# A change to a kernel

A Trainium2 kernel in Tile. Each change is traced through the code before it is run; then its result is given, and at the end why.

## The inputs

From the reference program:

~~~python
D_MODEL = 2048
BATCH = 1
SEQ = 256
DEPTH = 1
CONV_WIDTH = D_MODEL // 2
CONV_K = 3
HEAD_DIM = 128
ATTN_WIDTH = D_MODEL // 2
N_HEADS = ATTN_WIDTH // HEAD_DIM
D_FF = 4 * D_MODEL
BLOCK_Q = 128
EPS = 1e-6
SPLIT_SIZES = (CONV_WIDTH, CONV_WIDTH, CONV_WIDTH,
               ATTN_WIDTH, ATTN_WIDTH, ATTN_WIDTH,
               N_HEADS, D_MODEL, D_MODEL)
IN_COLS = sum(SPLIT_SIZES)
SPLIT_POINTS = tuple(int(v) for v in np.cumsum(SPLIT_SIZES)[:-1])
ATTN_WIDTH_2 = D_MODEL // 2
ATTN_HEAD_DIM = 128
N_ATTN_HEADS = ATTN_WIDTH_2 // ATTN_HEAD_DIM
SSM_WIDTH = D_MODEL - ATTN_WIDTH_2
SSM_HEAD_DIM = 64
N_SSM_HEADS = SSM_WIDTH // SSM_HEAD_DIM
N_SSM_GROUPS = 2
SSM_HEADS_PER_GROUP = N_SSM_HEADS // N_SSM_GROUPS
D_STATE = 128
SSM_CONV = 4
SSM_CHUNK = 256
SSM_CONV_CH = SSM_WIDTH + 2 * N_SSM_GROUPS * D_STATE
MOBA_BLOCK = 256
MOBA_TOPK = 3
MOBA_Q_CHUNK = 32
REL_BUCKETS = 32
REL_MAX_DIST = 128
FFN_DIM = 5632
FFN_CONV = 3
_drawn_inputs = setup_inputs
def setup_inputs(seed=0):
    out = dict(first_inputs(seed))
    for name, value in second_inputs(seed + 1).items():
        if name != "x":
            out[name + "_2"] = value
    return out
def setup_inputs(seed=0):
    import zlib
    import numpy as np
    out = dict(_drawn_inputs(seed))
    spreads = {}
    factors = {'g_mix': 2.786,
     'b_gate': 8.0,
     'g_mlp': 3.231,
     'g_final': 2.797,
     'b_ada_2': 3.964,
     'norm_mix_g_2': 3.108,
     'rel_bias_2': 3.818,
     'attn_norm_g_2': 5.19,
     'conv_ssm_b_2': 32.357,
     'd_skip_2': 196.433,
     'ssm_norm_g_2': 5.956,
     'norm_ffn_g_2': 3.938,
     'conv_ffn_b_2': 21.662}
    for name, (base, spread) in spreads.items():
        noise = np.random.default_rng([zlib.crc32(name.encode()), seed]).standard_normal(out[name].shape)
        drawn = base * np.exp(spread * noise) if base else spread * noise
        out[name] = __import__('jax').numpy.asarray(drawn.astype(out[name].dtype))
    for name, factor in factors.items():
        out[name] = (out[name] * factor).astype(out[name].dtype)
    return out
~~~

## The kernel

This version passes the check below. Parts that the changes do not touch are left out, as marked.

~~~python
from contextlib import ExitStack
import concourse.bass as bass
import concourse.tile as tile
from concourse import mybir
from concourse._compat import with_exitstack
F32 = mybir.dt.float32
FR = mybir.dt.float32r
AF = mybir.ActivationFunctionType
OP = mybir.AluOpType
AX = mybir.AxisListType
P = 128
S = 256
D = 2048
KT = D // P
EPS = 1e-6
# ... lines 16 to 18 left out
N_UP = 22
VEC = {}
_o = 0
for _n, _w in (("g_mix", 16), ("b_gate", 32), ("conv_w", 24), ("g_mlp", 16), ("b_ada", 96),
# ... lines 23 to 27 left out
NVEC = _o
@with_exitstack
def body(ctx: ExitStack, tc: tile.TileContext, x_d, vec_d, con_d, rel_d, relc_d, gfin_d, c_d, fg_d,
         wf_d, wdt_d, win_d, wco_d, wao_d, wmix_d, wff1_d, wff2_d, wada_d, win2_d, wout_d, wup_d,
         wdn_d, rscr, xscr, out):
    nc = tc.nc
    V, A, T, G = nc.vector, nc.scalar, nc.tensor, nc.gpsimd
    cp = ctx.enter_context(tc.tile_pool(name="cp", bufs=1))
    wp = ctx.enter_context(tc.tile_pool(name="wp", bufs=3))
    sb = ctx.enter_context(tc.tile_pool(name="sb", bufs=1))
    tp = ctx.enter_context(tc.tile_pool(name="tp", bufs=2))
    acc = ctx.enter_context(tc.tile_pool(name="acc", bufs=2, space=bass.MemoryType.PSUM))
    smp = ctx.enter_context(tc.tile_pool(name="smp", bufs=4, space=bass.MemoryType.PSUM))
    def bank(name):
        return smp.tile([P, 512], F32, tag="sm", name=name)
    def q4(shape, name, dt=F32):
        return sb.tile(shape, dt, tag="q4", bufs=6, name=name)
    def a8(name, dt=FR):
        return sb.tile([P, 8, S], dt, tag="a8", bufs=2, name=name)
    def r8(name, shape=(P, D)):
        return sb.tile(list(shape), F32, tag="r8", bufs=2, name=name)
    def act_tiles(name):
        hs = [sb.tile([P, 4, S], FR, tag="actH", bufs=4, name=f"{name}H{i}") for i in range(4)]
        ls = [sb.tile([P, 4, S], FR, tag="actL", bufs=4, name=f"{name}L{i}") for i in range(4)]
        return [(hs[i][:, k, :], ls[i][:, k, :]) for i in range(4) for k in range(4)]
    def act_chunk(name, i):
# ... lines 54 to 69 stand in the diff
    ones = con[:, 256:384]
    slow = con[:, 512:640]
    cmask = con[:, 640:1024]
# ... lines 73 to 79 stand in the diff
    mod = cp.tile([P, 96], F32, name="mod")
    def ada():
        i = n_ada[0]
        n_ada[0] += 1
        w = wp.tile([P, D], F32, tag="wraw", name=f"wada{i}")
# ... lines 85 to 154 stand in the diff
        G.tensor_tensor(dst, dst, mhalf[:, :w], op=OP.pow)
    def bcast_tok(r, name, square_too=False):
# ... lines 157 to 163 stand in the diff
        o = r8(name)
        for b in range(4):
            ps = bank(f"{name}p{b}")
            for k in range(4):
                i = 4 * b + k
                T.transpose(ps[:, k * P:(k + 1) * P], cols[:, i:i + 1].to_broadcast([P, P]), ident)
            A.activation(o[:, b * 512:(b + 1) * 512], ps, AF.Copy)
        return o
    def two(bc):
        return bc[:, None, :].to_broadcast([P, 2, S])
# ... lines 174 to 180 stand in the diff
    def t_chunk(src, i, gname, acts):
        h, l = act_chunk(gname, i)
        for b in range(2):
            ps = bank(f"tr{gname}{i}{b}")
            for k in range(2):
                kt = 4 * i + 2 * b + k
                for t in range(2):
                    T.transpose(ps[:, k * S + t * P:k * S + (t + 1) * P],
                                src[:, t, kt * P:(kt + 1) * P], ident)
            for k in range(2):
                kk = 2 * b + k
                kt = 4 * i + kk
                A.activation(h[:, kk, :], ps[:, k * S:(k + 1) * S], AF.Copy, scale=vc(gname, kt))
                V.scalar_tensor_tensor(l[:, kk, :], ps[:, k * S:(k + 1) * S], vc(gname, kt),
                                       h[:, kk, :].bitcast(F32), op0=OP.mult, op1=OP.subtract)
        acts.extend((h[:, k, :], l[:, k, :]) for k in range(4))
# ... lines 197 to 215 stand in the diff
                    tt = tp.tile([P, S], F32, tag="t1k", bufs=6, name="nt")
                    A.activation(h[:, kk, :], ps[:, k * S:(k + 1) * S], AF.Identity,
                                 bias=bv[:, kt:kt + 1], scale=av[:, kt:kt + 1])
                    V.tensor_scalar(tt, ps[:, k * S:(k + 1) * S], av[:, kt:kt + 1],
                                    bv[:, kt:kt + 1], op0=OP.mult, op1=OP.add)
                    V.tensor_tensor(l[:, kk, :], tt, h[:, kk, :].bitcast(F32), op=OP.subtract)
            acts.extend((h[:, k, :], l[:, k, :]) for k in range(4))
        return acts
    def log1p_exp_neg_abs(xt, n, name):
        e = cp.tile([P, n], F32, name=name + "e")
        V.scalar_tensor_tensor(e, xt, -1.0, xt, op0=OP.mult, op1=OP.max)
        A.activation(e, e, AF.Exp, scale=-1.0)
        s = cp.tile([P, n], F32, name=name + "s")
        V.tensor_scalar(s, e, 2.0, None, op0=OP.add)
        V.reciprocal(s, s)
        V.tensor_tensor(s, s, e, op=OP.mult)
        z = cp.tile([P, n], F32, name=name + "z")
        V.tensor_tensor(z, s, s, op=OP.mult)
        p = cp.tile([P, n], F32, name=name + "p")
        V.tensor_scalar(p, z, 1.0 / 17.0, None, op0=OP.mult)
        for d in (15, 13, 11, 9, 7, 5, 3):
            V.scalar_tensor_tensor(p, p, 1.0 / d, z, op0=OP.add, op1=OP.mult)
        V.tensor_scalar(s, s, 2.0, None, op0=OP.mult)
        V.scalar_tensor_tensor(p, p, 1.0, s, op0=OP.add, op1=OP.mult)
        return p
    def head(h, qT, kT, vt, hl, bias):
        sp = bank(f"s{h}")
        q, k = qT[:, hl, :], kT[:, hl, :]
        mm(sp[:, 0:P], q[:, 0:P], k[:, 0:P], True, bias is not None)
        mm(sp[:, P:3 * P], q[:, P:S], k, False, bias is not None)
        s = tp.tile([P, 384], F32, tag="t15", bufs=4, name="s_sb")
        if bias is None:
            sel = ident[0:8, h:h + 1].to_broadcast([8, P])
            mm(sp[:, 0:P], sel, negc[0:8, 0:P], False, True)
            mm(sp[:, P:3 * P], sel, negc[0:8, :], False, True)
            V.scalar_tensor_tensor(s[:, 0:P], sp[:, 0:P], cum[:, h:h + 1], cmask[:, 0:P],
                                   op0=OP.add, op1=OP.add)
            V.scalar_tensor_tensor(s[:, P:3 * P], sp[:, P:3 * P], cum[:, 8 + h:9 + h],
                                   cmask[:, P:3 * P], op0=OP.add, op1=OP.add)
        else:
            V.tensor_tensor(s[:, 0:P], sp[:, 0:P], bias[:, h, P:S], op=OP.add)
            V.tensor_tensor(s[:, P:3 * P], sp[:, P:3 * P], bias[:, h, :], op=OP.add)
        st = tp.tile([P, 6], F32, tag="st", bufs=4, name="st")
        for i, sl in enumerate((slice(0, P), slice(P, 3 * P))):
            V.tensor_reduce(st[:, i:i + 1], s[:, sl], axis=AX.X, op=OP.max, negate=True)
            A.activation(s[:, sl], s[:, sl], AF.Exp, bias=st[:, i:i + 1],
                         accum_out=st[:, 2 + i:3 + i])
        V.reciprocal(st[:, 4:6], st[:, 2:4])
        for i, sl in enumerate((slice(0, P), slice(P, 3 * P))):
            V.tensor_scalar(s[:, sl], s[:, sl], st[:, 4 + i:5 + i], None, op0=OP.mult)
        pp = bank(f"pt{h}")
        for i in range(3):
            T.transpose(pp[:, i * P:(i + 1) * P], s[:, i * P:(i + 1) * P], ident)
        pT = tp.tile([P, 384], F32, tag="t15", bufs=4, name="pT")
        A.activation(pT, pp[:, 0:384], AF.Copy)
        o = bank(f"o{h}")
# ... lines 272 to 278 stand in the diff
            ss_chunk(x_t[:, t, n * 512:(n + 1) * 512], ss0, t, n)
# ... lines 280 to 291 stand in the diff
    for t in range(2):
        V.scalar_tensor_tensor(fx[:, 8 * t:8 * t + 8], fps[:, 8 * t:8 * t + 8], rs0[:, t:t + 1], bf,
                               op0=OP.mult, op1=OP.add)
    flp = log1p_exp_neg_abs(fx, 16, "f")
    V.scalar_tensor_tensor(flp, fx, 0.0, flp, op0=OP.min, op1=OP.subtract)
    cps = bank("cps")
    mm(cps[:, 0:8], utri, flp[:, 0:8], True, True)
    mm(cps[:, 8:16], utri, flp[:, 8:16], False, False)
    mm(cps[:, 8:16], ones, flp[:, 0:8], False, True)
    cum = cp.tile([P, 16], F32, name="cum")
    A.activation(cum, cps[:, 0:16], AF.Copy)
    ncp = bank("ncp")
    for t in range(2):
# ... lines 305 to 352 stand in the diff
        ps = bblock(win_d, 6 + j, h1, f"q{j}")
        qT = q4([P, 4, S], f"qT{j}")
        for b in range(2):
            V.scalar_tensor_tensor(qT[:, 2 * b:2 * b + 2, :], pv(ps, b), SCALE, two(rbc),
                                   op0=OP.mult, op1=OP.mult)
        ps = bblock(win_d, 8 + j, h1, f"k{j}")
        kT = q4([P, 4, S], f"kT{j}")
        for b in range(2):
            V.tensor_tensor(kT[:, 2 * b:2 * b + 2, :], pv(ps, b), two(rbc), op=OP.mult)
# ... lines 362 to 368 stand in the diff
            A.activation(ath[:, h, :], o, AF.Copy)
            V.tensor_tensor(atl[:, h, :], o, ath[:, h, :].bitcast(F32), op=OP.subtract)
    at = [(ath[:, k, :], atl[:, k, :]) for k in range(8)]
    mg = []
    mgt = []
    gas = {}
    def attn_out(j):
        ps = bblock(wao_d, j, at, f"ao{j}")
        g = gas.pop(j)
        for b in range(2):
            sl = slice(4 * j + 2 * b, 4 * j + 2 * b + 2)
            gb = g[:, 2 * b:2 * b + 2, :]
            V.tensor_tensor(gb, pv(ps, b), gb, op=OP.mult)
            V.tensor_tensor(merged[:, sl, :], merged[:, sl, :], gb, op=OP.add)
    gas[0] = gate(16, 16, "ga0")
    gas[1] = gate(17, 20, "ga1")
    attn_out(0)
    gas[2] = gate(18, 24, "ga2")
    attn_out(1)
    gas[3] = gate(19, 28, "ga3")
    attn_out(2)
    attn_out(3)
    for j in range(4):
        h, l = act_chunk("mg", j)
        for b in range(2):
# ... lines 394 to 400 stand in the diff
    for n in range(4):
        cs = slice(n * 512, (n + 1) * 512)
        xr = q4([P, 2, 512], f"xr{n}")
# ... lines 404 to 410 stand in the diff
    V.tensor_reduce(rs1, ss1, axis=AX.X, op=OP.add)
    pow_rstd(rs1, rs1, 1.0 / D)
    rbm = bcast_tok(rs1, "rbm")
    gf_bc = r8("gf_bc")
    A.dma_start(gf_bc, gfin_d.partition_broadcast(P))
    ssa = cp.tile([P, 2, 4], F32, name="ssa")
    ssb = cp.tile([P, 2, 4], F32, name="ssb")
    xsv = xscr.rearrange("(t p) d -> p t d", p=P)
    def ff1(j):
        ps = bblock(wff1_d, j, h2, f"ff1_{j}")
        uh = q4([P, 4, S], f"uh{j}", FR)
# ... lines 422 to 428 stand in the diff
        return [(uh[:, k, :], ul[:, k, :]) for k in range(4)]
# ... lines 430 to 438 stand in the diff
                    ss_chunk(x1[:, t, cs], ssb, t, n)
            if last:
                A.dma_start(xsv[:, :, cs], x1[:, :, cs])
    us = {0: ff1(0), 1: ff1(1), 2: ff1(2)}
    for c in range(N_FF // 2):
        ff2(c, us.pop(2 * c) + us.pop(2 * c + 1), c == N_FF // 2 - 1)
        for j in (2 * c + 3, 2 * c + 4):
            if j < N_FF:
                us[j] = ff1(j)
    while n_ada[0] < 96:
        ada()
    V.tensor_tensor(mod, mod, vec[:, VEC["b_ada"]:VEC["b_ada"] + 96], op=OP.add)
    am = cp.tile([P, 16], F32, name="am")
    V.scalar_tensor_tensor(am, mod[:, 16:32], 1.0, vec[:, VEC["norm_mix_g"]:VEC["norm_mix_g"] + 16],
                           op0=OP.add, op1=OP.mult)
    af = cp.tile([P, 16], F32, name="af")
    V.scalar_tensor_tensor(af, mod[:, 64:80], 1.0, vec[:, VEC["norm_ffn_g"]:VEC["norm_ffn_g"] + 16],
                           op0=OP.add, op1=OP.mult)
    ra = cp.tile([P, 2], F32, name="ra")
# ... lines 458 to 468 stand in the diff
    relc = q4([32, 768], "relc")
    A.dma_start(relc, relc_d)
    rps = bank("rps")
    mm(rps[0:8, 0:384], rel, relc[:, 0:384], True, True)
    rsb = q4([8, 384], "rsb")
    V.tensor_tensor(rsb, rps[0:8, 0:384], relc[0:8, 384:768], op=OP.add)
    A.dma_start(rscr, rsb)
    toep = r8("toep", (P, 8, S))
    for b in range(2):
        fl = q4([P, 4, S], f"fl{b}")
        A.dma_start(fl, bass.AP(tensor=rscr.tensor, offset=rscr.offset + 4 * b * 384,
                                ap=[[1, P], [384, 4], [1, S]]))
        for k in range(2):
            tps = bank(f"tps{b}{k}")
            mm(tps, flip, fl[:, 2 * k:2 * k + 2, :].rearrange("p h c -> p (h c)"), True, True)
            A.activation(toep[:, 4 * b + 2 * k:4 * b + 2 * k + 2, :].rearrange("p h c -> p (h c)"),
                         tps, AF.Copy)
    def conv4(ps, ch0, name):
        y = q4([P, 4, S], name)
        for k in range(4):
            src = ps[:, k // 2, (k % 2) * S:(k % 2 + 1) * S]
            A.activation(y[:, k, :], src, AF.Identity, scale=vc("conv_ssm_w", 36 + ch0 + k),
                         bias=vc("conv_ssm_b", ch0 + k))
            for tap in (1, 2, 3):
                V.scalar_tensor_tensor(y[:, k, tap:], src[:, :S - tap],
                                       vc("conv_ssm_w", (3 - tap) * 12 + ch0 + k), y[:, k, tap:],
                                       op0=OP.mult, op1=OP.add)
        return y
    ps = bblock(win2_d, 10, h3, "bc")
    bc = conv4(ps, 8, "bcs")
    A.activation(bc, bc, AF.Silu)
    dps = small_proj(wdt_d, 16, h3, "wdt")
    dtx = cp.tile([P, 32], F32, name="dtx")
    for t in range(2):
        V.tensor_tensor(dtx[:, 16 * t:16 * t + 16], dps[:, 16 * t:16 * t + 16],
                        vec[:, VEC["dt_bias"]:VEC["dt_bias"] + 16], op=OP.add)
    dt = log1p_exp_neg_abs(dtx, 32, "dt")
    V.scalar_tensor_tensor(dt, dtx, 0.0, dt, op0=OP.max, op1=OP.add)
# ... lines 507 to 518 left out
    cat = sb.tile([P, KT, S], F32, tag="xs", name="cat")
    xhT = a8("xhT", F32)
    Xt = sb.tile([P, 2, 1024], F32, tag="a8", bufs=2, name="Xt")
    def ssm_x(j):
        ps = bblock(win2_d, 6 + j, h3, f"xs{j}")
        y = conv4(ps, 4 * j, f"xsc{j}")
        A.activation(xhT[:, 4 * j:4 * j + 4, :], y, AF.Silu)
        for t in range(2):
            xp = bank(f"xp{j}{t}")
            for k in range(4):
                T.transpose(xp[:, k * P:(k + 1) * P], xhT[:, 4 * j + k, t * P:(t + 1) * P], ident)
            o = 16 * t + 8 * j
            V.tensor_tensor(Xt[:, t, 512 * j:512 * j + 512].rearrange("p (h d) -> p h d", h=8),
                            xp.rearrange("p (h d) -> p h d", h=8),
                            dt[:, o:o + 8, None].to_broadcast([P, 8, 64]), op=OP.mult)
    def ssm_heads(j):
        for pr in range(4):
            yp = bank(f"yp{j}{pr}")
            for r in range(2):
                h = 8 * j + 2 * pr + r
                la = tp.tile([P, S], F32, tag="t1k", bufs=6, name="la")
# ... lines 540 to 542 left out
                dps = bank(f"dps{h}")
                mm(dps[:, 0:S], la[:, 0:P], uones, True, False)
                mm(dps[:, P:S], adt[:, 16 + h:17 + h].to_broadcast([P, P]), utri, False, True)
                mm(dps[:, S:384], la[:, P:S], utri, False, True)
                m = tp.tile([P, 384], F32, tag="t15", bufs=4, name="mx")
# ... lines 548 to 550 left out
                mm(o[:, 0:S], Xt[:, 0, h * 64:h * 64 + 64], m[:, 0:S], True, False)
                mm(o[:, P:S], Xt[:, 1, h * 64:h * 64 + 64], m[:, S:384], False, True)
            kt = 4 * j + pr
            V.scalar_tensor_tensor(cat[:, 8 + kt, :], xhT[:, kt, :], vc("d_skip", kt), yp[:, 0:S],
                                   op0=OP.mult, op1=OP.add)
    def rms_ch(k0, nk, inv_n, name):
        sacc = tp.tile([P, S], F32, tag="t1k", bufs=6, name=name + "a")
        for i in range(nk):
            if i == 0:
                A.activation(sacc, cat[:, k0, :], AF.Square)
            else:
                sq = tp.tile([P, S], F32, tag="t1k", bufs=6, name="sq")
# ... lines 563 to 572 stand in the diff
            kt = 4 * i + k
            V.scalar_tensor_tensor(cat[:, kt, :], cat[:, kt, :], vc(gname, kt - off), r,
                                   op0=OP.mult, op1=OP.mult)
        for b in range(2):
            split(h[:, 2 * b:2 * b + 2, :], l[:, 2 * b:2 * b + 2, :],
                  cat[:, 4 * i + 2 * b:4 * i + 2 * b + 2, :])
        acts.extend((h[:, k, :], l[:, k, :]) for k in range(4))
    ssm_x(0)
    ssm_x(1)
    ssm_heads(0)
    ssm_heads(1)
    for j in range(2):
        ps = bblock(win2_d, 0 + j, h3, f"q2{j}")
        qT = q4([P, 4, S], f"qT2{j}")
        for b in range(2):
            A.activation(qT[:, 2 * b:2 * b + 2, :], pv(ps, b), AF.Copy, scale=SCALE)
        ps = bblock(win2_d, 2 + j, h3, f"k2{j}")
        kT = q4([P, 4, S], f"kT2{j}")
        for b in range(2):
            A.activation(kT[:, 2 * b:2 * b + 2, :], pv(ps, b), AF.Copy)
# ... lines 593 to 599 stand in the diff
            V.tensor_copy(cat[:, h, :], o)
    ratt = rms_ch(0, 8, 1.0 / 1024, "ratt")
    gm_bc = bcast_cols(mod[:, 32:48], "gm_bc")
    rss = []
    for j in range(2):
        ps = bblock(win2_d, 8 + j, h3, f"z{j}")
        z = q4([P, 4, S], f"zs{j}")
        for b in range(2):
            A.activation(z[:, 2 * b:2 * b + 2, :], pv(ps, b), AF.Silu)
        sl = slice(8 + 4 * j, 12 + 4 * j)
        V.tensor_tensor(cat[:, sl, :], cat[:, sl, :], z, op=OP.mult)
        if j == 0:
            rss.append(rms_ch(8, 4, 1.0 / 512, "rss0"))
    ca = []
    cat_split(0, ratt, "attn_norm_g", 0, ca)
    cat_split(1, ratt, "attn_norm_g", 0, ca)
    cat_split(2, rss[0], "ssm_norm_g", 8, ca)
    cat_split(3, rms_ch(12, 4, 1.0 / 512, "rss1"), "ssm_norm_g", 8, ca)
    x3 = sb.tile([P, 2, D], F32, tag="xs", name="x3")
    ss3 = cp.tile([P, 2, 4], F32, name="ss3")
    for n in range(4):
        cs = slice(n * 512, (n + 1) * 512)
        xr = q4([P, 2, 512], f"x2r{n}")
# ... lines 623 to 630 stand in the diff
    rs3 = cp.tile([P, 2], F32, name="rs3")
    V.tensor_reduce(rs3, ss3, axis=AX.X, op=OP.add)
    pow_rstd(rs3, rs3, 1.0 / D)
    h4 = norm2(x3, rs3, af, mod[:, 48:64], "h4")
    gf2 = bcast_cols(mod[:, 80:96], "gf2")
    fg = r8("fg")
    A.dma_start(fg, fg_d.partition_broadcast(P))
    ss4 = cp.tile([P, 2, 4], F32, name="ss4")
    def up(j):
        ps = bblock(wup_d, j, h4, f"up{j}")
        u = q4([P, 4, S], f"vhl{j}", FR)
        uh, ul = u[:, 0:2, :], u[:, 2:4, :]
        y = q4([P, 4, S], f"up{j}s")
        for k in range(4):
            ch = 2 * j + k if k < 2 else 44 + 2 * j + k - 2
            src = ps[:, k // 2, (k % 2) * S:(k % 2 + 1) * S]
            A.activation(y[:, k, :], src, AF.Identity, scale=vc("conv_ffn_w", 176 + ch),
                         bias=vc("conv_ffn_b", ch))
            for tap in (1, 2):
                V.scalar_tensor_tensor(y[:, k, tap:], src[:, :S - tap],
                                       vc("conv_ffn_w", (2 - tap) * 88 + ch), y[:, k, tap:],
                                       op0=OP.mult, op1=OP.add)
        A.activation(y[:, 0:2, :], y[:, 0:2, :], AF.Silu)
        V.tensor_tensor(y[:, 0:2, :], y[:, 0:2, :], y[:, 2:4, :], op=OP.mult)
        split(uh, ul, y[:, 0:2, :])
        return [(uh[:, k, :], ul[:, k, :]) for k in range(2)]
# ... lines 657 to 674 stand in the diff
    pow_rstd(rs4, rs4, 1.0 / D)
# ... lines 676 to 683 stand in the diff
    import concourse.bacc as bacc
    from concourse.bass_utils import run_bass_kernel_spmd
    i = {k: np.asarray(v) for k, v in inputs.items()}
    def pack(w):
        k, n = w.shape
        w = w.reshape(k // 512, 4, P, n // 512, 512).transpose(3, 0, 2, 1, 4)
# ... lines 690 to 696 stand in the diff
        return np.broadcast_to(a.reshape(1, -1), (P, a.size))
    vec = {
        "g_mix": cols(i["g_mix"]), "b_gate": cols(i["b_gate"]), "conv_w": cols(i["conv_w"]),
        "g_mlp": cols(i["g_mlp"]), "b_ada": cols(i["b_ada_2"]),
        "norm_mix_g": cols(i["norm_mix_g_2"]), "attn_norm_g": cols(i["attn_norm_g_2"]),
        "conv_ssm_w": cols(i["conv_ssm_w_2"]), "conv_ssm_b": cols(i["conv_ssm_b_2"]),
        "d_skip": cols(np.repeat(i["d_skip_2"].reshape(-1), 64)),
        "ssm_norm_g": cols(i["ssm_norm_g_2"]), "norm_ffn_g": cols(i["norm_ffn_g_2"]),
        "conv_ffn_w": cols(i["conv_ffn_w_2"]), "conv_ffn_b": cols(i["conv_ffn_b_2"]),
        "dt_bias": rows(i["dt_bias_2"]), "b_f": rows(i["b_f"]), "a_log": rows(i["a_log_2"]),
    }
    f32 = np.float32
    ar = np.arange(P)
    up = (ar[:, None] <= ar[None, :]).astype(f32)
    con = np.zeros((P, 1152), f32)
    con[:, 0:128] = np.eye(P, dtype=f32)
    con[:, 128:256] = up
    con[:, 256:384] = 1.0
    con[:, 384:512] = up
    con[:, 512:640] = (ar[:, None] > ar[None, :]).astype(f32)
    cm = np.where(ar[None, :] <= ar[:, None], f32(0.0), f32(NEG))
    con[:, 640:768] = cm
    con[:, 896:1024] = cm
    con[:, 1024:1152] = np.eye(P, dtype=f32)[::-1]
    dist = 255 - np.arange(384)
    n_ = np.maximum(dist, 0)
    nf = np.maximum(n_, 16).astype(f32)
    large = 16 + (np.log(nf / f32(16)) / f32(np.log(8.0)) * f32(16)).astype(np.int32)
    bucket = np.where(n_ < 16, n_, np.minimum(large, 31))
    relc = np.zeros((32, 768), f32)
    relc[bucket, np.arange(384)] = 1.0
    relc[0:8, 384:] = np.where(dist >= 0, f32(0.0), f32(NEG))[None, :]
    w = i["w_in"][0]
    w2 = i["w_in_2"][0]
    wu = i["w_up_2"][0].reshape(D, 2, N_UP, 256).transpose(0, 2, 1, 3).reshape(D, 2 * 5632)
    arrays = {
        "x": np.ascontiguousarray(i["x"][0]),
# ... lines 734 to 756 left out
    feed, args = {}, []
    for name, a in arrays.items():
        feed["in_" + name] = a
        args.append(nc.dram_tensor("in_" + name, a.shape, F32, kind="ExternalInput").ap())
    args.append(nc.dram_tensor("rel_scratch", (8, 384), F32, kind="Internal").ap())
    args.append(nc.dram_tensor("x_scratch", (S, D), F32, kind="Internal").ap())
    args.append(nc.dram_tensor("out_0_dram", (1, S, D), F32, kind="ExternalOutput").ap())
# ... lines 764 to 767 left out
~~~

## The check

Each version is built for the chip and then run in the instruction-level simulator with its race detector on. The run must end, and the outputs must be finite and agree with the reference within bounds. A version can fail by a data race, a semaphore race, a deadlock, NaN or inf, wrong values, a read of memory that it has not written, or a refusal by the build. The simulator fills memory that was never written with NaN and refuses most reads of bytes that still belong to an earlier tile. Tile gives a tile its slot at its first write; tiles of one tag take their slots in the order in which the code first writes them, while other ready work may be reordered; a deadlock over slots is found when the kernel is built.

## Change 1, to the kernel above

~~~diff
--- before.py
+++ after.py
@@ -54,16 +54,15 @@
         h = sb.tile([P, 4, S], FR, tag="actH", bufs=4, name=f"{name}H{i}")
         l = sb.tile([P, 4, S], FR, tag="actL", bufs=4, name=f"{name}L{i}")
         return h, l
+    xv = x_d.rearrange("(t p) d -> p t d", p=P)
     x_t = sb.tile([P, 2, D], F32, tag="xs", name="x_t")
-    for t in range(2):
-        nc.sync.dma_start(x_t[:, t, :], x_d[t * P:(t + 1) * P, :])
+    ident = cp.tile([P, P], F32, name="ident")
+    A.dma_start(ident, con_d[:, 0:128])
+    nc.sync.dma_start(x_t[:, :, 0:512], xv[:, :, 0:512])
+    vec = cp.tile([P, NVEC], F32, name="vec")
+    A.dma_start(vec[:, 0:16], vec_d[:, 0:16])
     con = cp.tile([P, 1152], F32, name="con")
-    A.dma_start(con, con_d)
-    vec = cp.tile([P, NVEC], F32, name="vec")
-    A.dma_start(vec, vec_d)
     c_bc = r8("c_bc")
-    A.dma_start(c_bc, c_d.partition_broadcast(P))
-    ident = con[:, 0:128]
     uones = con[:, 128:384]
     utri = con[:, 128:256]
     gmask = con[:, 128:512]
@@ -73,7 +72,7 @@
     flip = con[:, 1024:1152]
     def vc(name, i):
         return vec[:, VEC[name] + i:VEC[name] + i + 1]
-    mhalf = cp.tile([P, S], F32, name="mhalf")
+    mhalf = cp.tile([P, 2], F32, name="mhalf")
     V.memset(mhalf, -0.5)
     n_ada = [0]
     n_pc = [0]
@@ -85,70 +84,85 @@
         nc.sync.dma_start(w, wada_d[i])
         V.scalar_tensor_tensor(w, w, 1.0, c_bc, op0=OP.mult, op1=OP.mult,
                                accum_out=mod[:, i:i + 1])
-    def piece(src):
+    def piece(src, parts=1):
         n_pc[0] += 1
         if n_ada[0] < 96 and n_pc[0] > 12 and n_ada[0] < (n_pc[0] - 12) * 0.45:
             ada()
         raw = wp.tile([P, 2048], F32, tag="wraw", name=f"wraw{n_pc[0]}")
-        nc.sync.dma_start(raw, src)
         h = wp.tile([P, 2048], FR, tag="wH", name=f"wH{n_pc[0]}")
-        A.activation(h, raw, AF.Copy)
         l = wp.tile([P, 2048], FR, tag="wL", name=f"wL{n_pc[0]}")
-        V.tensor_tensor(l, raw, h.bitcast(F32), op=OP.subtract)
+        w = 2048 // parts
+        for i in range(parts):
+            sl = slice(i * w, (i + 1) * w)
+            nc.sync.dma_start(raw[:, sl], src[:, sl])
+            A.activation(h[:, sl], raw[:, sl], AF.Copy)
+            V.tensor_tensor(l[:, sl], raw[:, sl], h[:, sl].bitcast(F32), op=OP.subtract)
         return h.rearrange("p (k n) -> p k n", k=4), l.rearrange("p (k n) -> p k n", k=4)
     def mm(o, l, r, first, last):
         T.matmul(o, l, r, start=first, stop=last, skip_group_check=True)
-    def bblock(W, nb, acts, name):
+    def bblock(W, nb, acts, name, pre=None, nk=None, parts=1):
         ps = acc.tile([P, 2, 512], F32, tag="acc", name=name)
-        nk = len(acts) // 4
+        nk = nk or len(acts) // 4
+        def o(n):
+            return ps[:, n // 2, (n % 2) * S:(n % 2 + 1) * S]
         for kg in range(nk):
-            h, l = piece(W[nb, kg])
-            for k in range(4):
-                xh, xl = acts[4 * kg + k]
-                for n in range(4):
-                    o = ps[:, n // 2, (n % 2) * S:(n % 2 + 1) * S]
-                    w = h[:, k, n * P:(n + 1) * P]
-                    mm(o, w, xh, kg == 0 and k == 0 and n % 2 == 0, False)
-                    mm(o, w, xl, False, False)
-            for k in range(4):
-                xh, xl = acts[4 * kg + k]
-                for n in range(4):
-                    o = ps[:, n // 2, (n % 2) * S:(n % 2 + 1) * S]
-                    mm(o, l[:, k, n * P:(n + 1) * P], xh, False, kg == nk - 1 and k == 3)
+            if pre is not None:
+                pre(kg)
+            h, l = piece(W[nb, kg], parts if kg == 0 else 1)
+            last = kg == nk - 1
+            xs = acts[4 * kg:4 * kg + 4]
+            def hi(k, n):
+                w = h[:, k, n * P:(n + 1) * P]
+                mm(o(n), w, xs[k][0], kg == 0 and k == 0 and n % 2 == 0, False)
+                mm(o(n), w, xs[k][1], False, False)
+            def lo(k, n):
+                mm(o(n), l[:, k, n * P:(n + 1) * P], xs[k][0], False, last and k == 3)
+            for ns in ((0, 1), (2, 3)) if last else (range(4),):
+                for f in (hi, lo):
+                    for k in range(4):
+                        for n in ns:
+                            f(k, n)
         return ps
-    def ablock(W, nb, kgs, acts, name):
-        ps = acc.tile([P, 2, 512], F32, tag="acc", name=name)
+    def ablock(W, nb, kgs, acts, name, small=False):
+        if small:
+            ps = [bank(f"{name}_{t}") for t in range(2)]
+        else:
+            pt = acc.tile([P, 2, 512], F32, tag="acc", name=name)
+            ps = [pt[:, t, :] for t in range(2)]
         for i, kg in enumerate(kgs):
             h, l = piece(W[nb, kg])
-            for k in range(4):
-                xh, xl = acts[4 * i + k]
-                for t in range(2):
-                    ts = slice(t * P, (t + 1) * P)
-                    mm(ps[:, t, :], xh[:, ts], h[:, k, :], i == 0 and k == 0, False)
-                    mm(ps[:, t, :], xl[:, ts], h[:, k, :], False, False)
-            for k in range(4):
-                xh, xl = acts[4 * i + k]
-                for t in range(2):
-                    ts = slice(t * P, (t + 1) * P)
-                    mm(ps[:, t, :], xh[:, ts], l[:, k, :], False, i == len(kgs) - 1 and k == 3)
+            last = i == len(kgs) - 1
+            xs = acts[4 * i:4 * i + 4]
+            def hi(k, t):
+                ts = slice(t * P, (t + 1) * P)
+                mm(ps[t], xs[k][0][:, ts], h[:, k, :], i == 0 and k == 0, False)
+                mm(ps[t], xs[k][1][:, ts], h[:, k, :], False, False)
+            def lo(k, t):
+                mm(ps[t], xs[k][0][:, t * P:(t + 1) * P], l[:, k, :], False, last and k == 3)
+            for tt in ((0,), (1,)) if last else ((0, 1),):
+                for f in (hi, lo):
+                    for k in range(4):
+                        for t in tt:
+                            f(k, t)
         return ps
     def small_proj(w_d, n, acts, name):
-        raw = cp.tile([P, KT * n], F32, name=name + "raw")
-        A.dma_start(raw, w_d)
-        h = cp.tile([P, KT * n], FR, name=name + "h")
-        A.activation(h, raw, AF.Copy)
-        l = cp.tile([P, KT * n], FR, name=name + "l")
-        V.tensor_tensor(l, raw, h.bitcast(F32), op=OP.subtract)
-        ps = bank(name + "ps")
-        for k in range(KT):
-            xh, xl = acts[k]
-            for t in range(2):
-                o = ps[:, t * n:(t + 1) * n]
-                ts = slice(t * P, (t + 1) * P)
-                mm(o, xh[:, ts], h[:, k * n:(k + 1) * n], k == 0 and t == 0, False)
-                mm(o, xl[:, ts], h[:, k * n:(k + 1) * n], False, False)
-                mm(o, xh[:, ts], l[:, k * n:(k + 1) * n], False, k == KT - 1)
-        return ps
+        h, l = piece(w_d)
+        h = h.rearrange("p a (b n) -> p (a b) n", n=P)
+        l = l.rearrange("p a (b n) -> p (a b) n", n=P)
+        ps = bank(name + "c")
+        for f in range(2):
+            for k in range(KT):
+                if f == 0:
+                    mm(ps[:, 0:S], h[:, k, :], acts[k][0], k == 0, False)
+                    mm(ps[:, 0:S], h[:, k, :], acts[k][1], False, False)
+                else:
+                    mm(ps[:, 0:S], l[:, k, :], acts[k][0], False, k == KT - 1)
+        c = tp.tile([P, S], F32, tag="t1k", bufs=6, name=name + "s")
+        A.activation(c[0:n, :], ps[0:n, 0:S], AF.Copy)
+        tr = bank(name + "t")
+        for t in range(2):
+            T.transpose(tr[:, t * n:(t + 1) * n], c[0:n, t * P:(t + 1) * P], ident[0:n, 0:n])
+        return tr
     def pow_rstd(dst, ms_src, inv_n):
         V.tensor_scalar(dst, ms_src, inv_n, EPS, op0=OP.mult, op1=OP.add)
         w = dst.shape[-1]
@@ -157,7 +171,7 @@
         ps = bank(name + "p")
         for t in range(2):
             T.transpose(ps[:, t * P:(t + 1) * P], r[:, t:t + 1].to_broadcast([P, P]), ident)
-        bc = tp.tile([P, S], F32, tag="rbc", bufs=2, name=name)
+        bc = tp.tile([P, S], F32, tag="rbc", bufs=4, name=name)
         A.activation(bc, ps[:, :S], AF.Copy)
         return bc
     def bcast_cols(cols, name):
@@ -174,7 +188,7 @@
     def pv(ps, b):
         return ps[:, b, :].rearrange("p (n t) -> p n t", n=2)
     def junk():
-        return tp.tile([P, 512], F32, tag="t2k", bufs=3, name="junk")
+        return tp.tile([P, 512], F32, tag="t2k", bufs=4, name="junk")
     def split(h, l, src):
         A.activation(h, src, AF.Copy)
         V.tensor_tensor(l, src, h.bitcast(F32), op=OP.subtract)
@@ -197,19 +211,22 @@
     def ss_chunk(src, ssq, t, n):
         A.activation(junk(), src, AF.Square, accum_out=ssq[:, t, n:n + 1])
     def norm2(src, r, av, bv, name):
-        dg = tp.tile([P, 2, P], F32, tag="t1k", bufs=6, name=name + "dg")
-        for t in range(2):
-            V.tensor_scalar(dg[:, t, :], ident, r[:, t:t + 1], None, op0=OP.mult)
         acts = []
         for i in range(4):
             h, l = act_chunk(name, i)
+            xs = []
+            for t in range(2):
+                xc = tp.tile([P, 512], F32, tag="t2k", bufs=4, name="xc")
+                V.tensor_scalar(xc, src[:, t, i * 512:(i + 1) * 512], r[:, t:t + 1], None,
+                                op0=OP.mult)
+                xs.append(xc)
             for b in range(2):
                 ps = bank(f"tr{name}{i}{b}")
-                for k in range(2):
-                    kt = 4 * i + 2 * b + k
-                    for t in range(2):
-                        mm(ps[:, k * S + t * P:k * S + (t + 1) * P],
-                           src[:, t, kt * P:(kt + 1) * P], dg[:, t, :], k == 0 and t == 0, True)
+                for t in range(2):
+                    for k in range(2):
+                        kk = 2 * b + k
+                        T.transpose(ps[:, k * S + t * P:k * S + (t + 1) * P],
+                                    xs[t][:, kk * P:(kk + 1) * P], ident)
                 for k in range(2):
                     kk = 2 * b + k
                     kt = 4 * i + kk
@@ -272,7 +289,16 @@
         mm(o[:, 0:S], vt[:, 0, hl * P:(hl + 1) * P], pT[:, 0:S], True, False)
         mm(o[:, P:S], vt[:, 1, hl * P:(hl + 1) * P], pT[:, S:384], False, True)
         return o[:, 0:S]
-    A.activation(c_bc, c_bc, AF.Silu)
+    h1 = []
+    def feed(kg):
+        if kg:
+            cs = slice(kg * 512, (kg + 1) * 512)
+            nc.sync.dma_start(x_t[:, :, cs], xv[:, :, cs])
+        t_chunk(x_t, kg, "g_mix", h1)
+    cc0 = bblock(win_d, 2, h1, "cc0", pre=feed, nk=4, parts=4)
+    A.dma_start(con, con_d)
+    A.dma_start(vec[:, 16:], vec_d[:, 16:])
+    A.dma_start(c_bc, c_d.partition_broadcast(P))
     ss0 = cp.tile([P, 2, 4], F32, name="ss0")
     for n in range(4):
         for t in range(2):
@@ -280,12 +306,52 @@
     rs0 = cp.tile([P, 2], F32, name="rs0")
     V.tensor_reduce(rs0, ss0, axis=AX.X, op=OP.add)
     pow_rstd(rs0, rs0, 1.0 / D)
-    h1 = []
-    for i in range(4):
-        t_chunk(x_t, i, "g_mix", h1)
     rbc = bcast_tok(rs0, "rbc0")
     rbc2 = tp.tile([P, S], F32, tag="rbc2", bufs=1, name="rbc2")
     V.tensor_tensor(rbc2, rbc, rbc, op=OP.mult)
+    A.activation(c_bc, c_bc, AF.Silu)
+    cyh = a8("cyh")
+    cyl = a8("cyl")
+    for j in range(2):
+        ps = cc0 if j == 0 else bblock(win_d, 2 + j, h1, f"cc{j}")
+        ccs = q4([P, 4, S], f"ccs{j}")
+        for b in range(2):
+            V.tensor_tensor(ccs[:, 2 * b:2 * b + 2, :], pv(ps, b), two(rbc2), op=OP.mult)
+        ps = bblock(win_d, 4 + j, h1, f"cv{j}")
+        for b in range(2):
+            V.tensor_tensor(ccs[:, 2 * b:2 * b + 2, :], pv(ps, b), ccs[:, 2 * b:2 * b + 2, :],
+                            op=OP.mult)
+        y = q4([P, 4, S], f"y{j}")
+        for k in range(4):
+            ch = 4 * j + k
+            A.activation(y[:, k, :], ccs[:, k, :], AF.Copy, scale=vc("conv_w", 16 + ch))
+            for tap in (1, 2):
+                V.scalar_tensor_tensor(y[:, k, tap:], ccs[:, k, :S - tap],
+                                       vc("conv_w", (2 - tap) * 8 + ch), y[:, k, tap:],
+                                       op0=OP.mult, op1=OP.add)
+        V.tensor_tensor(y, y, rbc[:, None, :].to_broadcast([P, 4, S]), op=OP.mult)
+        ps = bblock(win_d, 0 + j, h1, f"cb{j}")
+        for b in range(2):
+            V.tensor_tensor(y[:, 2 * b:2 * b + 2, :], pv(ps, b), y[:, 2 * b:2 * b + 2, :],
+                            op=OP.mult)
+            sl = slice(4 * j + 2 * b, 4 * j + 2 * b + 2)
+            split(cyh[:, sl, :], cyl[:, sl, :], y[:, 2 * b:2 * b + 2, :])
+    cy = [(cyh[:, k, :], cyl[:, k, :]) for k in range(8)]
+    def gate(nb, off, name):
+        ps = bblock(win_d, nb, h1, name)
+        g = q4([P, 4, S], name + "s")
+        for b in range(2):
+            V.tensor_tensor(g[:, 2 * b:2 * b + 2, :], pv(ps, b), two(rbc), op=OP.mult)
+        for k in range(4):
+            A.activation(g[:, k, :], g[:, k, :], AF.Sigmoid, bias=vc("b_gate", off + k))
+        return g
+    merged = sb.tile([P, KT, S], F32, tag="xs", name="merged")
+    for j in range(4):
+        g = gate(12 + j, 4 * j, f"gc{j}")
+        ps = bblock(wco_d, j, cy, f"co{j}")
+        for b in range(2):
+            V.tensor_tensor(merged[:, 4 * j + 2 * b:4 * j + 2 * b + 2, :], pv(ps, b),
+                            g[:, 2 * b:2 * b + 2, :], op=OP.mult)
     fps = small_proj(wf_d, 8, h1, "wf")
     fx = cp.tile([P, 16], F32, name="fx")
     bf = vec[:, VEC["b_f"]:VEC["b_f"] + 8]
@@ -305,48 +371,6 @@
         T.transpose(ncp[0:8, t * P:(t + 1) * P], cum[:, 8 * t:8 * t + 8], ident)
     negc = cp.tile([8, S], F32, name="negc")
     A.activation(negc, ncp[0:8, 0:S], AF.Copy, scale=-1.0)
-    cyh = a8("cyh")
-    cyl = a8("cyl")
-    for j in range(2):
-        ps = bblock(win_d, 2 + j, h1, f"cc{j}")
-        ccs = q4([P, 4, S], f"ccs{j}")
-        for b in range(2):
-            V.tensor_tensor(ccs[:, 2 * b:2 * b + 2, :], pv(ps, b), two(rbc2), op=OP.mult)
-        ps = bblock(win_d, 4 + j, h1, f"cv{j}")
-        for b in range(2):
-            V.tensor_tensor(ccs[:, 2 * b:2 * b + 2, :], pv(ps, b), ccs[:, 2 * b:2 * b + 2, :],
-                            op=OP.mult)
-        y = q4([P, 4, S], f"y{j}")
-        for k in range(4):
-            ch = 4 * j + k
-            A.activation(y[:, k, :], ccs[:, k, :], AF.Copy, scale=vc("conv_w", 16 + ch))
-            for tap in (1, 2):
-                V.scalar_tensor_tensor(y[:, k, tap:], ccs[:, k, :S - tap],
-                                       vc("conv_w", (2 - tap) * 8 + ch), y[:, k, tap:],
-                                       op0=OP.mult, op1=OP.add)
-        V.tensor_tensor(y, y, rbc[:, None, :].to_broadcast([P, 4, S]), op=OP.mult)
-        ps = bblock(win_d, 0 + j, h1, f"cb{j}")
-        for b in range(2):
-            V.tensor_tensor(y[:, 2 * b:2 * b + 2, :], pv(ps, b), y[:, 2 * b:2 * b + 2, :],
-                            op=OP.mult)
-            sl = slice(4 * j + 2 * b, 4 * j + 2 * b + 2)
-            split(cyh[:, sl, :], cyl[:, sl, :], y[:, 2 * b:2 * b + 2, :])
-    cy = [(cyh[:, k, :], cyl[:, k, :]) for k in range(8)]
-    def gate(nb, off, name):
-        ps = bblock(win_d, nb, h1, name)
-        g = q4([P, 4, S], name + "s")
-        for b in range(2):
-            V.tensor_tensor(g[:, 2 * b:2 * b + 2, :], pv(ps, b), two(rbc), op=OP.mult)
-        for k in range(4):
-            A.activation(g[:, k, :], g[:, k, :], AF.Sigmoid, bias=vc("b_gate", off + k))
-        return g
-    merged = sb.tile([P, KT, S], F32, tag="xs", name="merged")
-    for j in range(4):
-        g = gate(12 + j, 4 * j, f"gc{j}")
-        ps = bblock(wco_d, j, cy, f"co{j}")
-        for b in range(2):
-            V.tensor_tensor(merged[:, 4 * j + 2 * b:4 * j + 2 * b + 2, :], pv(ps, b),
-                            g[:, 2 * b:2 * b + 2, :], op=OP.mult)
     ath = a8("ath")
     atl = a8("atl")
     for j in range(2):
@@ -362,7 +386,7 @@
         ps = ablock(win_d, 10 + j, range(4), h1, f"v{j}")
         vt = q4([P, 2, 512], f"vt{j}")
         for t in range(2):
-            A.activation(vt[:, t, :], ps[:, t, :], AF.Copy, scale=rs0[:, t:t + 1])
+            A.activation(vt[:, t, :], ps[t], AF.Copy, scale=rs0[:, t:t + 1])
         for hl in range(4):
             h = 4 * j + hl
             o = head(h, qT, kT, vt, hl, None)
@@ -394,7 +418,6 @@
             split(h[:, 2 * b:2 * b + 2, :], l[:, 2 * b:2 * b + 2, :],
                   merged[:, 4 * j + 2 * b:4 * j + 2 * b + 2, :])
         mg.extend((h[:, k, :], l[:, k, :]) for k in range(4))
-    xv = x_d.rearrange("(t p) d -> p t d", p=P)
     x1 = sb.tile([P, 2, D], F32, tag="xs", name="x1")
     ss1 = cp.tile([P, 2, 4], F32, name="ss1")
     h2 = []
@@ -404,7 +427,7 @@
         A.dma_start(xr, xv[:, :, cs])
         ps = ablock(wmix_d, n, range(4), mg, f"mix{n}")
         for t in range(2):
-            V.tensor_tensor(x1[:, t, cs], ps[:, t, :], xr[:, t, :], op=OP.add)
+            V.tensor_tensor(x1[:, t, cs], ps[t], xr[:, t, :], op=OP.add)
             ss_chunk(x1[:, t, cs], ss1, t, n)
         t_chunk(x1, n, "g_mlp", h2)
     rs1 = cp.tile([P, 2], F32, name="rs1")
@@ -422,7 +445,7 @@
         ul = q4([P, 4, S], f"ul{j}", FR)
         for b in range(2):
             sl = slice(2 * b, 2 * b + 2)
-            r = tp.tile([P, 2, S], F32, tag="t2k", bufs=3, name="ur")
+            r = tp.tile([P, 2, S], F32, tag="t2k", bufs=4, name="ur")
             V.scalar_tensor_tensor(r, pv(ps, b), 0.0, two(rbm), op0=OP.max, op1=OP.mult)
             A.activation(r, r, AF.Square)
             split(uh[:, sl, :], ul[:, sl, :], r)
@@ -430,9 +453,9 @@
     def ff2(c, u, last):
         for n in range(4):
             cs = slice(n * 512, (n + 1) * 512)
-            ps = ablock(wff2_d, n, (2 * c, 2 * c + 1), u, f"ff2_{c}_{n}")
+            ps = ablock(wff2_d, n, (2 * c, 2 * c + 1), u, f"ff2_{c}_{n}", True)
             for t in range(2):
-                V.tensor_tensor(x1[:, t, cs], ps[:, t, :], x1[:, t, cs], op=OP.add)
+                V.tensor_tensor(x1[:, t, cs], ps[t], x1[:, t, cs], op=OP.add)
                 if last:
                     ss_chunk(x1[:, t, cs], ssa, t, n)
                     V.tensor_tensor(x1[:, t, cs], x1[:, t, cs], gf_bc[:, cs], op=OP.mult)
@@ -458,11 +481,11 @@
     V.tensor_reduce(ra, ssa, axis=AX.X, op=OP.add)
     rb = cp.tile([P, 2], F32, name="rb")
     V.tensor_reduce(rb, ssb, axis=AX.X, op=OP.add)
+    re = cp.tile([P, 2], F32, name="re")
+    V.tensor_scalar(re, ra, EPS / D, EPS * EPS, op0=OP.mult, op1=OP.add)
+    V.scalar_tensor_tensor(rb, rb, 1.0 / D, re, op0=OP.mult, op1=OP.add)
+    G.tensor_tensor(rb, rb, mhalf, op=OP.pow)
     pow_rstd(ra, ra, 1.0 / D)
-    V.tensor_tensor(rb, rb, ra, op=OP.mult)
-    V.tensor_tensor(rb, rb, ra, op=OP.mult)
-    pow_rstd(rb, rb, 1.0 / D)
-    V.tensor_tensor(rb, rb, ra, op=OP.mult)
     h3 = norm2(x1, rb, am, mod[:, 0:16], "h3")
     rel = cp.tile([32, 8], F32, name="rel")
     A.dma_start(rel, rel_d)
@@ -563,10 +586,11 @@
                 A.activation(sq, cat[:, k0 + i, :], AF.Square)
                 V.tensor_tensor(sacc, sacc, sq, op=OP.add)
         ps = bank(name + "p")
-        mm(ps[:, 0:S], ones, sacc, True, True)
-        r = tp.tile([P, S], F32, tag="t1k", bufs=6, name=name + "r")
-        pow_rstd(r, ps[:, 0:S], inv_n)
-        return r
+        for t in range(2):
+            mm(ps[:, t:t + 1], sacc[:, t * P:(t + 1) * P], ones[:, 0:1], t == 0, True)
+        r = cp.tile([P, 2], F32, name=name + "r")
+        pow_rstd(r, ps[:, 0:2], inv_n)
+        return bcast_tok(r, name + "b")
     def cat_split(i, r, gname, off, acts):
         h, l = act_chunk("cat", i)
         for k in range(4):
@@ -593,7 +617,7 @@
         ps = ablock(win2_d, 4 + j, range(4), h3, f"v2{j}")
         vt = q4([P, 2, 512], f"vt2{j}")
         for t in range(2):
-            A.activation(vt[:, t, :], ps[:, t, :], AF.Copy)
+            A.activation(vt[:, t, :], ps[t], AF.Copy)
         for hl in range(4):
             h = 4 * j + hl
             o = head(h, qT, kT, vt, hl, toep)
@@ -623,8 +647,8 @@
         A.dma_start(xr, xsv[:, :, cs])
         ps = ablock(wout_d, n, range(4), ca, f"wo{n}")
         for t in range(2):
-            tm = tp.tile([P, 512], F32, tag="t2k", bufs=3, name="tm")
-            V.tensor_tensor(tm, ps[:, t, :], gm_bc[:, cs], op=OP.mult)
+            tm = tp.tile([P, 512], F32, tag="t2k", bufs=4, name="tm")
+            V.tensor_tensor(tm, ps[t], gm_bc[:, cs], op=OP.mult)
             V.scalar_tensor_tensor(x3[:, t, cs], xr[:, t, :], ra[:, t:t + 1], tm,
                                    op0=OP.mult, op1=OP.add)
             ss_chunk(x3[:, t, cs], ss3, t, n)
@@ -657,18 +681,21 @@
     def down(c, u, last):
         for n in range(4):
             cs = slice(n * 512, (n + 1) * 512)
-            ps = ablock(wdn_d, n, (c,), u, f"dn{c}_{n}")
+            ps = ablock(wdn_d, n, (c,), u, f"dn{c}_{n}", True)
             for t in range(2):
-                tm = tp.tile([P, 512], F32, tag="t2k", bufs=3, name="tm")
-                V.tensor_tensor(tm, ps[:, t, :], gf2[:, cs], op=OP.mult)
+                tm = tp.tile([P, 512], F32, tag="t2k", bufs=4, name="tm")
+                V.tensor_tensor(tm, ps[t], gf2[:, cs], op=OP.mult)
                 V.tensor_tensor(x3[:, t, cs], x3[:, t, cs], tm, op=OP.add)
                 if last:
                     ss_chunk(x3[:, t, cs], ss4, t, n)
+                    V.tensor_tensor(x3[:, t, cs], x3[:, t, cs], fg[:, cs], op=OP.mult)
     us = {0: up(0), 1: up(1), 2: up(2)}
     for c in range(N_UP // 2):
+        if c == N_UP // 2 - 2:
+            us[N_UP - 1] = up(N_UP - 1)
         down(c, us.pop(2 * c) + us.pop(2 * c + 1), c == N_UP // 2 - 1)
         for j in (2 * c + 3, 2 * c + 4):
-            if j < N_UP:
+            if j < N_UP - 1:
                 us[j] = up(j)
     rs4 = cp.tile([P, 2], F32, name="rs4")
     V.tensor_reduce(rs4, ss4, axis=AX.X, op=OP.add)
@@ -676,8 +703,10 @@
     for t in range(2):
         for n in range(2):
             cs = slice(n * 1024, (n + 1) * 1024)
-            V.scalar_tensor_tensor(x3[:, t, cs], x3[:, t, cs], rs4[:, t:t + 1], fg[:, cs],
-                                   op0=OP.mult, op1=OP.mult)
+            if n == 0:
+                A.activation(x3[:, t, cs], x3[:, t, cs], AF.Copy, scale=rs4[:, t:t + 1])
+            else:
+                V.tensor_scalar(x3[:, t, cs], x3[:, t, cs], rs4[:, t:t + 1], None, op0=OP.mult)
             nc.sync.dma_start(out[0, t * P:(t + 1) * P, cs], x3[:, t, cs])
 def kernel(**inputs):
     import numpy as np
@@ -690,7 +719,9 @@
         return np.ascontiguousarray(w).reshape(n // 512, k // 512, P, 2048)
     def packs(w):
         k, n = w.shape
-        return np.ascontiguousarray(w.reshape(KT, P, n).transpose(1, 0, 2)).reshape(P, KT * n)
+        o = np.zeros((P, KT, P), w.dtype)
+        o[:, :, :n] = w.reshape(KT, P, n).transpose(1, 0, 2)
+        return o.reshape(P, KT * P)
     def cols(a):
         return a.reshape(-1, P).T
     def rows(a):
~~~

### Trace

1. Hunks in diff order:
 - Prologue: `ident` gets its own cp tile; only `vec[:, 0:16]` and chunk 0 of `x_t` load first.
 - `mhalf` shrinks to [P, 2].
 - `piece` gains `parts`; `bblock` gains `pre`, `nk`, `parts` and a regrouped matmul order; `ablock` returns a list and may use two "sm" banks.
 - `small_proj` now goes through `piece`, padded weights and a transpose.
 - "rbc" goes from 2 to 4 buffers, "t2k" from 3 to 4.
 - `norm2` scales into `xc` and transposes.
 - `feed`/`cc0` come first, with the `con`, `vec` and `c_bc` loads behind; the conv and gate block moves ahead of `wf`.
 - `rb` algebra, `rms_ch`, the `ps[t]` consumers, the `up`/`down` order, the final scaling and `packs` change.

2. Are any late-loaded bytes read early? Before `A.dma_start(con, con_d)` the only work is `cc0` with `feed`. `t_chunk` reads `ident` (its own DMA), `x_t` and `vc("g_mix", kt)`. "g_mix" is the first VEC entry with width 16, so kt 0..15 lies in `vec[:, 0:16]`. `feed(0)` uses chunk 0, loaded in the prologue; `feed(1)` to `feed(3)` each load columns kg*512 before reading them. `c_bc` is read only by `ada`, which needs `n_pc[0] > 12`; `cc0` makes 4 pieces, and the load and Silu are written before piece 5. `con` views and the rest of `vec` are first read after that. Every early read has its writer.

3. Does `bblock` work with an empty `acts`? `nk=4` is passed, and `xs = acts[4 * kg:4 * kg + 4]` follows `pre(kg)`, which extends the same list `h1` by four. With `parts=4`, slice i covers columns 512i..512i+511, which is exactly k = i; all 2048 columns are written.

4. Do the accumulation flags survive the regrouping? For kg 0 of 4, hi runs k=0, n=0..3: start is set at n=0 (bank 0) and n=2 (bank 1). n=1 and n=3 find cleared bits and overwrite, since the Trainium skill's PSUM page says a starting matmul clears the whole bank's bits on the quadrants it writes, here all four. Later matmuls add. On kg 3 the order is n 0,1 hi then lo, then n 2,3, none with start. Each output receives three products per k, as before. Closed.

5. `ablock`: non-small, start falls at i=0, k=0 for t=0 and t=1, each its own bank. With `small` and one kg (`down`), `last` holds at once: t=0 runs hi k=0 (start) to lo k=3, then t=1 in the other bank. "sm" has 4 slots, so one call holds two while the next takes two. PSUM stays at 4 + 4 banks. All six printed callers now index `ps[t]`. Closed.

6. `small_proj`: the piece is [P, 2048] and `packs` gives P by KT*P = 2048. h arrives as [P, 4, 512]; "p a (b n) -> p (a b) n" has strides 512 and 128 with b = 4, so it merges to 16 by 128. The matmul puts weight column on partition, token on column: [128, 256]. Start comes once, at k=0. Rows 0..n-1 are copied to `c`; only those rows are read. The transpose of `c[0:n, 128 tokens]` with `ident[0:n, 0:n]` gives [128, n] at columns t*n. That is the layout `fps[:, 8 * t:...]` and `dps[:, 16 * t:...]` read. Does padding pollute? Its columns are zero and go unread. Closed.

7. `mhalf` width: `pow_rstd` slices `mhalf[:, :w]`. Callers are rs0, rs1, ra, rs3, rs4 and the new `r`, all [P, 2]; the former [P, S] caller in `rms_ch` is gone.

8. `rms_ch`: stationary `sacc[:, t*P:(t+1)*P]`, moving `ones[:, 0:1]`, so output column t holds the channel sum per token. t=0 starts and clears the bank; t=1 writes its own column with the bit clear and overwrites. Vector reads PSUM into `r` in SBUF, and GpSimd works on SBUF only. `bcast_tok` then returns [P, S], which `cat_split` expects. "rbc" holds at most ratt, rss0 and rss1 at once: three of four slots, with rbc and rbm already done. The three cp names differ.

9. `norm2`: xc for chunk i, token half t; transposing columns kk*P gives kt = 4i+kk at columns k*S + t*P, the old positions. Two xc per i fit four slots.

10. `rb` algebra: old is ra·(ssb·ra²/D + EPS)^-½ = (ssb/D + EPS/ra²)^-½, with 1/ra² = ssa/D + EPS. New `re` = ssa·EPS/D + EPS². Equal; `ra` is still the raw sum there, since `pow_rstd(ra...)` comes after.

11. Can reordering lock slots? "xs" has one slot: the `x_t` reads (`t_chunk`, `ss_chunk`) all precede `merged`. `cc0` holds one "acc" slot until rbc2 is ready; that needs only ss0, a small bank and `ident`, and cv0 takes the other slot. "actH" still holds h1 until gate ga3, before the mg chunks. `wf` reads h1 before that. a8: cy is consumed before ath. Nothing waits in a circle.

12. `up`/`down`: at c=8 the j values 19 and 20 are built; at c=9 `up(21)` comes first, with 18, 19, 20 live. q4 then holds four u tiles and one y, five of six. c=9 pops 18, 19; c=10 pops 20, 21. Every key exists once.

13. Final scaling: on the last c, `ss_chunk` reads x3, then x3 is multiplied by `fg`; the end multiplies by rs4. The product is unchanged, and Tile orders these accesses on x3. ACT Copy with a per-partition scale is legal: the Trainium skill's ScalarE page allows [128,1] pointer scales.

14. Space: added are rbc 2 KiB, t2k 2 KiB, ident 0.5 KiB and a few tiny tiles. Removed are about 1 KiB of mhalf and 4.5 KiB of projection tiles. The total does not grow materially. Feed lines 734 to 756 are left out; `packs` fixes the shape there.

15. No fault was found. The riskiest new access is the `cc0` block that runs ahead of most loads; `A.dma_start(vec[:, 0:16], vec_d[:, 0:16])` with the separate `ident` load closes it. The forecast is a pass, the residual doubt lying in builder rules for the new small matmul and transpose shapes.

Verdict before the run: it passes the check (chance of passing: 87 in 100).

### Result

The version passed the check.

## Why change 1 passed

A near version deadlocked:

~~~text
DeadlockException: Deadlock detected!
Tile g_mlpH0_5973 (needed by I-5980, InstActivation from kernel.py::203) is waiting for a slot of tag 'actH' of pool 'sb' (bufs=4); all of that tag's slots are held by mgH0_5811, mgH1_5817, mgH2_5823, mgH3_5829.
Tile wH109_6247 (needed by I-6250, InstActivation from kernel.py::98) is waiting for a slot of tag 'wH' of pool 'wp' (bufs=3); all of that tag's slots are held by wH106_6154, wH107_6184, wH108_6217.
Tile mix2_0_6148 (needed by I-6159, InstMatmult from kernel.py::102) is waiting for a slot of tag 'sm' of pool 'smp' (bufs=4); all of that tag's slots are held by trg_mlp00_5975, trg_mlp01_5984, trg_mlp10_6128, trg_mlp11_6137.
[cut]
~~~

From that version to this one:

~~~diff
--- before.py
+++ after.py
@@ -124,6 +124,10 @@
                             f(k, n)
         return ps
-    def ablock(W, nb, kgs, acts, name):
-        ps = [bank(f"{name}_{t}") for t in range(2)]
+    def ablock(W, nb, kgs, acts, name, small=False):
+        if small:
+            ps = [bank(f"{name}_{t}") for t in range(2)]
+        else:
+            pt = acc.tile([P, 2, 512], F32, tag="acc", name=name)
+            ps = [pt[:, t, :] for t in range(2)]
         for i, kg in enumerate(kgs):
             h, l = piece(W[nb, kg])
@@ -450,5 +454,5 @@
         for n in range(4):
             cs = slice(n * 512, (n + 1) * 512)
-            ps = ablock(wff2_d, n, (2 * c, 2 * c + 1), u, f"ff2_{c}_{n}")
+            ps = ablock(wff2_d, n, (2 * c, 2 * c + 1), u, f"ff2_{c}_{n}", True)
             for t in range(2):
                 V.tensor_tensor(x1[:, t, cs], ps[t], x1[:, t, cs], op=OP.add)
@@ -678,5 +682,5 @@
         for n in range(4):
             cs = slice(n * 512, (n + 1) * 512)
-            ps = ablock(wdn_d, n, (c,), u, f"dn{c}_{n}")
+            ps = ablock(wdn_d, n, (c,), u, f"dn{c}_{n}", True)
             for t in range(2):
                 tm = tp.tile([P, 512], F32, tag="t2k", bufs=4, name="tm")
~~~

The place most likely to break is the `wmix_d` loop, where each pass calls `ablock` and then `t_chunk(x1, n, "g_mlp", h2)`. `t_chunk` fills "sm" banks and needs an "actH" slot to empty them. All four "actH" slots are held by `mg`, which the matmuls of mix0 to mix3 read.

In the near version `ablock` always took `ps = [bank(f"{name}_{t}") for t in range(2)]`. Its message shows the circle. `g_mlpH0` waits on "actH", held by `mgH0` to `mgH3`. `mix2_0` waits on "sm", whose four slots hold `trg_mlp00`, `trg_mlp01`, `trg_mlp10` and `trg_mlp11`. Those banks cannot be emptied before `g_mlpH0` exists, and `mg` is not free before mix3 has run. The wait on `wH109` is likely a consequence.

Here mix uses the default `small=False`, hence `pt = acc.tile([P, 2, 512], F32, tag="acc", name=name)`. "acc" is freed by the `x1` adds, which need no "actH" slot, so mix3 finishes, `mg` is released and `t_chunk` proceeds. The deciding rule, from the message and the code: a tile that must finish before a tag is released may not wait on slots whose holders wait on that tag.

The trace in hindsight. Step 11 carries the verdict with "Nothing waits in a circle", which is true. Yet it tests "xs", `cc0`, h1, `wf` and a8, and never the `wmix_d` loop, where "actH" and "sm" meet. Step 5 describes the non-small path and counts six callers correctly, but does not say why mix must stay on "acc". Step 15 names the `cc0` loads as the riskiest access; the near run shows the mix loop was nearer to failing. Steps 2 and 14 lean on left-out lines: the end of the `VEC` table and the feed at 734 to 756. The pass settles the doubt about builder rules for the new matmul and transpose shapes in the simulator; a chip run is not run.

To carry over. When a change moves a matmul's accumulator to another PSUM tag, check every loop that interleaves it with transposes in that tag: see whether emptying those transposes needs a slot that only a later matmul of the same loop releases.
